# A change to a kernel

A Trainium2 kernel in Tile. Each change is traced through the code before it is run; then its result is given, and at the end why.

## The inputs

From the reference program:

~~~python
D_MODEL = 1024
BATCH = 1
SEQ = 256
DEPTH = 1
CHUNK = 64
PLE_DIM = 256
EPS = 1e-6
D_SGU = 1024
SGU_BLOCK = 128
SGU_HEADS = 8
SGU_HEAD_DIM = D_SGU // SGU_HEADS
D_CONV = 1024
CONV_WIDTH = 31
D_POOL = 1024
POOL_WINDOWS = (2, 4, 8, 16)
POOL_GROUPS = len(POOL_WINDOWS)
POOL_GROUP_DIM = D_POOL // POOL_GROUPS
N_BRANCH = 3
D_IN = 2 * D_SGU + 2 * D_CONV + D_POOL + N_BRANCH * D_MODEL
SPLITS = (2 * D_SGU, 2 * D_SGU + 2 * D_CONV, 2 * D_SGU + 2 * D_CONV + D_POOL)
D_FF = -(-8 * D_MODEL // (3 * 256)) * 256
DEPTH_2 = 2
N_MIXERS = 2
N_RET_LAYERS = (DEPTH_2 + 1) // 2
N_MLA_LAYERS = DEPTH_2 // 2
DN_ALPHA = (2.0 * DEPTH_2) ** 0.25
DN_BETA = (8.0 * DEPTH_2) ** -0.25
LN_EPS = 1e-5
ROPE_BASE = 10000.0
RET_HEADS = 4
RET_DK = D_MODEL // RET_HEADS
RET_DV = 2 * RET_DK
RET_HK = RET_HEADS * RET_DK
RET_HV = RET_HEADS * RET_DV
RET_IN = 2 * RET_HK + 2 * RET_HV
RET_CHUNK = 128
MLA_HEADS = 8
MLA_NOPE = 128
MLA_ROPE = 64
MLA_VDIM = 128
MLA_Q_RANK = 384
def setup_inputs(seed=0):
    out = dict(first_inputs(seed))
    for name, value in second_inputs(seed + 1).items():
        if name != "x":
            out[name + "_2"] = value
    return out
def setup_inputs(seed=0):
    import zlib
    import numpy as np
    out = dict(_drawn_inputs(seed))
    spreads = {}
    factors = {'g_sgu_v': 3.093,
     'b_sgu_v': 7.964,
     'b_dw': 3.241,
     'b_conv_ln': 7.104,
     'ret_gn_g_2': 8.0,
     'ret_gn_b_2': 8.0,
     'mla_q_norm_2': 8.0,
     'mla_kv_norm_2': 8.0,
     'peer_u_2': 2.939}
    for name, (base, spread) in spreads.items():
        noise = np.random.default_rng([zlib.crc32(name.encode()), seed]).standard_normal(out[name].shape)
        drawn = base * np.exp(spread * noise) if base else spread * noise
        out[name] = __import__('jax').numpy.asarray(drawn.astype(out[name].dtype))
    for name, factor in factors.items():
        out[name] = (out[name] * factor).astype(out[name].dtype)
    return out
~~~

## The kernel

This version passes the check below. Parts that the changes do not touch are left out, as marked.

~~~python
import math
from contextlib import ExitStack
import numpy as np
import concourse.bass as bass
import concourse.tile as tile
from concourse import mybir
from concourse._compat import with_exitstack
F32 = mybir.dt.float32
F32R = mybir.dt.float32r
F16 = mybir.dt.float16
I32 = mybir.dt.int32
U32 = mybir.dt.uint32
# ... lines 13 to 15 left out
P = 128
T = 256
D = 1024
KD = D // P
# ... lines 20 to 25 left out
PLAN = [
# ... lines 27 to 32 left out
    ("m_in", 8, 704), ("m_uqr", 3, 512), ("m_uqn", 3, 1024), ("m_kn", 2, 1024),
# ... lines 34 to 57 left out
C1 = float(np.float32(6.28125))
C2 = float(np.float32(0.0019350051879882812))
C3 = float(np.float32(TWO_PI - C1 - C2))
# ... lines 61 to 63 left out
BUD = {"w_conv": 1.25, "w_pin": 1.5, "w_u": 1.5, "w_v": 1.5, "w_gate": 2.4, "w_sgo": 0.9, "w_pgr": 0.0, "w_po": 0.9}
# ... lines 65 to 76 left out
def fused_kernel(ctx: ExitStack, tc: tile.TileContext, a: dict, out: bass.AP):
# ... lines 78 to 116 left out
    def issue_hi(limit):
        while st["hi"] < min(limit, len(units)):
# ... lines 119 to 121 left out
            if (n, i) not in F4:
                hi = wst.tile([P, 1024], F32R, tag="whi", name=f"whi{j}", bufs=AHEAD + 1)
                nc.scalar.activation(out=hi[:, :c], in_=raws[j][:, :c], func=AF.Copy)
# ... lines 125 to 141 left out
    def pump(budget):
        if not bg:
            return
        st["credit"] = min(st["credit"] + budget, 2.0)
# ... lines 146 to 161 left out
                    next(g)
                except StopIteration:
                    gens.remove(g)
                    if g in bg:
                        bg.remove(g)
    def take(name, i):
        j = st["use"]
        assert units[j][:2] == (name, i), (units[j], name, i)
        issue_split(j + 1)
        st["use"] += 1
        return splits.pop(j)
    def weight(name, i, budget=0.0):
        issue_split(st["use"] + 1 + AHEAD)
        w = take(name, i)
        pump(budget)
        return w
    def run_ahead(n=AHEAD):
        issue_split(st["use"] + n)
    def bank(i):
        return ps_big.tile([P, 512], F32, tag=f"bank{i}", name=f"bank{i}")
    def mm3(ps, w, x, start, stop):
        nc.tensor.matmul(ps, w[0], x[0], start=start, stop=False, skip_group_check=True)
        nc.tensor.matmul(ps, w[0], x[1], start=False, stop=False, skip_group_check=True)
        nc.tensor.matmul(ps, w[1], x[0], start=False, stop=stop, skip_group_check=True)
    def steps(stages, n):
        for t in range(n + len(stages) - 1):
            for i, f in enumerate(stages):
                if 0 <= t - i < n:
                    f(t - i)
            yield
    def lin_fm(name, xhl, nk, nf, evac, k0=0, budget=0.0, head=0, produce=None, post=None, i0=0, f_base=0, x32=None):
        def x_of(k):
            return xhl[:, 0, k0 + k, :], xhl[:, 1, k0 + k, :]
        if head:
            ws = [take(name, i0 + i) for i in range(head)]
            pss = [bank(i)[:, :T] for i in range(head)]
            stages = produce if isinstance(produce, list) else [produce] if produce else []
            pipe = steps(stages, nk)
            for _ in range(len(stages) + 1 if stages else 0):
                next(pipe)
            for k in range(nk):
                next(pipe, None)
                s = slice(k * P, (k + 1) * P)
                for i in range(head):
                    if len(ws[i]) == 1:
                        nc.tensor.matmul(pss[i], ws[i][0][:, s], x32[:, k0 + k, :], start=(k == 0), stop=(k == nk - 1), skip_group_check=True)
                    else:
                        mm3(pss[i], (ws[i][0][:, s], ws[i][1][:, s]), x_of(k), k == 0, k == nk - 1)
                if post:
                    post(k)
                if k == HS.get(name, nk - 1):
                    run_ahead(1)
            if post:
                post(None)
        w = None
        for f in range(head, nf):
            ps = ps_mm.tile([P, 512], F32, tag="mm", name="lps")
            for k in range(nk):
                t = f * nk + k
                if t % 8 == 0:
                    w = weight(name, i0 + t // 8, budget)
                s = slice((t % 8) * P, (t % 8 + 1) * P)
                if len(w) == 1:
                    nc.tensor.matmul(ps[:, :T], w[0][:, s], x32[:, k0 + k, :], start=(k == 0), stop=(k == nk - 1), skip_group_check=True)
                else:
                    mm3(ps[:, :T], (w[0][:, s], w[1][:, s]), x_of(k), k == 0, k == nk - 1)
                if t % 8 == 7:
                    issue_hi(st["use"] + 1 + AHEAD)
            if head and f == head:
                if post:
                    post(-1)
                for i in range(head):
                    evac(f_base + i, pss[i])
            evac(f_base + f, ps[:, :T])
    def tm_half(w, ps, o, xh, xl, ncol, first, last):
        n = min(512, ncol - o)
        nc.tensor.matmul(ps[:, :n], xh, w[0][:, o:o + n], start=first, stop=False, skip_group_check=True)
        nc.tensor.matmul(ps[:, :n], xh, w[1][:, o:o + n], start=False, stop=False, skip_group_check=True)
        nc.tensor.matmul(ps[:, :n], xl, w[0][:, o:o + n], start=False, stop=last, skip_group_check=True)
    def keep_warm(n):
# ... lines 242 to 248 stand in the diff
            w = take(name, i0 + k) if k < lead else weight(name, i0 + k, budget)
            if each:
                each(k)
            if mid and k == nk - 2:
                mid(psb)
            if after and k == nk - 1:
                table_ready()
# ... lines 256 to 262 stand in the diff
            keep_warm(warm)
        return psb
    def of_fm(xhl, k0=0):
        return lambda k, b: (xhl[:, 0, k0 + k, b * P:(b + 1) * P], xhl[:, 1, k0 + k, b * P:(b + 1) * P])
    def split_to(hi, lo, y):
        nc.scalar.activation(out=hi, in_=y, func=AF.Copy)
        nc.vector.tensor_tensor(out=lo, in0=y, in1=hi.bitcast(F32), op=ALU.subtract)
    def small(tag, n, dt=F32):
        return sm.tile([P, 8], dt, tag=tag, name=tag)[:, :n]
    def rstd_of(x, n):
        y, t = small("ry", n), small("rt", n)
        nc.vector.tensor_scalar(out=y.bitcast(I32), in0=x.bitcast(I32), scalar1=-0.5, scalar2=0x5F3759DF, op0=ALU.mult, op1=ALU.add)
        for _ in range(3):
            nc.vector.scalar_tensor_tensor(out=t, in0=y, scalar=-0.5, in1=y, op0=ALU.mult, op1=ALU.mult)
            nc.vector.tensor_tensor(out=t, in0=t, in1=x, op=ALU.mult)
            nc.vector.scalar_tensor_tensor(out=y, in0=t, scalar=1.5, in1=y, op0=ALU.add, op1=ALU.mult)
        return y
    nc.vector.memset(eps_t[:, 0:1], EPS1)
    nc.vector.memset(eps_t[:, 1:2], EPS2)
    def table_ready(func=AF.Sqrt):
        nc.scalar.activation(out=small("rt", 1), in_=eps_t[:, 0:1], func=func)
    def rstd_root(v, scale, eps, ahead=False):
        s, x = small("nm", 2), small("rx", 2)
        i = 0 if eps == EPS1 else 1
        nc.scalar.activation(out=s, in_=v, func=AF.Sqrt, scale=scale, bias=eps_t[:, i:i + 1])
        nc.vector.tensor_scalar(out=x, in0=v, scalar1=scale, scalar2=eps, op0=ALU.mult, op1=ALU.add)
        if ahead and GH:
            issue_hi(st["use"] + 3)
        return recip_root(s, x, 2)
    def recip_root(s, x, n):
        y, t = small("ry", n), small("rt", n)
        nc.vector.reciprocal(out=y, in_=s)
        nc.vector.scalar_tensor_tensor(out=t, in0=y, scalar=-0.5, in1=y, op0=ALU.mult, op1=ALU.mult)
        nc.vector.tensor_tensor(out=t, in0=t, in1=x, op=ALU.mult)
        nc.vector.scalar_tensor_tensor(out=y, in0=t, scalar=1.5, in1=y, op0=ALU.add, op1=ALU.mult)
        return y
    def ln_coeffs(rows, eps, root=False, ahead=False):
        return coeffs_of(ln_stats(rows), eps, root, ahead)
    def ln_stats(rows):
        bs = sm.tile([P, 2, 2, 6], F32, tag="bs", name="bs")
        mv = sm.tile([P, 2, 2], F32, tag="mv", name="mv")
        for b in range(2):
            for i, c in enumerate(rows[b]):
                nc.vector.bn_stats(out=bs[:, b, i, :], in_=c)
        for b in range(2):
            nc.vector.bn_aggr(out=mv[:, b, :], in_=bs[:, b, :len(rows[b]), :])
        return mv
    def coeffs_of(mv, eps, root=False, ahead=False):
        x, nm = small("rx", 2), small("nm", 2)
        if root:
            r = rstd_root(mv[:, :, 1], 1.0, eps, ahead)
        else:
            nc.vector.tensor_scalar(out=x, in0=mv[:, :, 1], scalar1=eps, scalar2=None, op0=ALU.add)
            r = rstd_of(x, 2)
        nc.vector.scalar_tensor_tensor(out=nm, in0=mv[:, :, 0], scalar=-1.0, in1=r, op0=ALU.mult, op1=ALU.mult)
        return r, nm
    def rms_coeff(rows, n, eps, junk):
        ss, x = sm.tile([P, 2, 2], F32, tag="ss", name="ss"), small("rx2", 2)
        for b in range(2):
            for i, c in enumerate(rows[b]):
                nc.scalar.activation(out=junk[:, :c.shape[-1]], in_=c, func=AF.Square, accum_out=ss[:, i, b:b + 1])
        if len(rows[0]) == 2:
            nc.vector.tensor_tensor(out=x, in0=ss[:, 0, :], in1=ss[:, 1, :], op=ALU.add)
        else:
            x = ss[:, 0, :]
        return rstd_root(x, 1.0 / n, eps, ahead=True)
    def transposes(src, k, ps):
        for b in range(2):
            nc.tensor.transpose(ps[:, b * P:(b + 1) * P], src[:, b, k * P:(k + 1) * P], ident)
    def ax():
        return ps_ax.tile([P, 512], F32, tag="ax", name="ax")
    def diags(r, pool):
        dgs = []
        for b in range(2):
            dg = pool.tile([P, P], F32, tag="dg", name="dg", bufs=2)
            nc.vector.tensor_scalar(out=dg, in0=ident, scalar1=r[:, b:b + 1], scalar2=None, op0=ALU.mult)
            dgs.append(dg)
        return dgs
    def spread(dgs, dst):
        ps = ax()
        for b in range(2):
            nc.tensor.matmul(ps[:, b * P:(b + 1) * P], ones, dgs[b], start=True, stop=True, skip_group_check=True)
        nc.vector.tensor_copy(out=dst, in_=ps[:, :T])
    def add_alpha_h(psb, h):
        for k in range(KD):
            for b in range(2):
                nc.tensor.matmul(psb[b][k // 4][:, (k % 4) * P:(k % 4 + 1) * P], h[:, k, b * P:(b + 1) * P], C("alphai"),
                                 start=False, stop=False, skip_group_check=True)
# ... lines 351 to 356 left out
    class LnTail:
        def __init__(self, y, g, b_, h, hl):
            self.y, self.g, self.b_, self.h, self.hl = y, g, b_, h, hl
        def after(self, psb):
            r, nm = ln_coeffs(psb, EPS2, root=True, ahead=True)
            for h in range(2):
                s_ = slice(512 * h, 512 * h + 512)
                nc.vector.tensor_scalar(out=self.y[:, 1, s_], in0=psb[1][h], scalar1=r[:, 1:2], scalar2=nm[:, 1:2], op0=ALU.mult, op1=ALU.add)
                nc.scalar.activation(out=self.y[:, 0, s_], in_=psb[0][h], func=AF.Identity, scale=r[:, 0:1], bias=nm[:, 0:1])
# ... lines 366 to 369 left out
        def split(self, k):
            if k in HA:
                nc.scalar.activation(out=self.hl[:, 0, k, :], in_=self.h[:, k, :], func=AF.Copy)
# ... lines 373 to 375 left out
    def sincos(ang, sn, cs, pool, n, c1=0.9, c2=1.2):
# ... lines 377 to 384 left out
        nc.vector.tensor_scalar(out=ang, in0=ang, scalar1=float(np.float32(3.1415925)), scalar2=float(np.float32(-3.1415925)), op0=ALU.min, op1=ALU.max)
# ... lines 386 to 416 left out
    def sq_mm(sq, k, ssp):
        for b in range(2):
            nc.tensor.matmul(ssp[:, b:b + 1], sq[:, b * P:(b + 1) * P], ones[:, 0:1], start=(k == 0 and b == 0), stop=(k == KD - 1),
                             skip_group_check=True)
# ... lines 421 to 433 left out
    for k in range(2):
        for b in range(2):
            nc.tensor.matmul(ssp[:, b:b + 1], gates[:, k, b * P:(b + 1) * P], ones[:, 0:1], start=(k == 0 and b == 0), stop=(k == 1),
                             skip_group_check=True)
# ... lines 438 to 443 left out
    def pr_x(k):
        nc.vector.scalar_tensor_tensor(out=hn32[:, k, :], in0=xT[:, k, :], scalar=V("g_mix_pre", k), in1=bA, op0=ALU.mult, op1=ALU.mult)
        nc.scalar.activation(out=hl[:, 0, k, :], in_=hn32[:, k, :], func=AF.Copy)
# ... lines 447 to 454 left out
    def tmp(pool, name):
        return pool.tile([P, T], F32, tag="sig", name=name, bufs=2)
    def ev_conv(f, ps):
        c = f // 2
        if f % 2 == 0:
            s = tmp(mx, "sig")
# ... lines 461 to 479 left out
    def conv_stats():
        bs = sm.tile([P, 32], F32, tag="cbs", name="cbs", bufs=1)[:, 0:24].rearrange("p (b g s) -> p b g s", b=2, g=2)
        for g in range(2):
# ... lines 483 to 486 left out
            for b in range(2):
# ... lines 488 to 492 left out
                nc.scalar.activation(out=acct[:, g, b, :], in_=ps, func=AF.Copy)
# ... lines 494 to 505 left out
    lin_fm("w_conv", hl, KD, 16, ev_conv, head=2, produce=[pr_x, pr_x2], budget=BUD["w_conv"], x32=hn32)
# ... lines 507 to 516 left out
    psb = lin_tm("w_pin", of_fm(hl), KD, budget=BUD["w_pin"])
    for b in range(2):
        for o in (0, 512):
            nc.scalar.activation(out=pin[:, b, o:o + 512], in_=psb[b][o // 512], func=AF.Copy)
# ... lines 521 to 523 left out
    lin_fm("w_u", hl, KD, 8, ev_u, budget=BUD["w_u"])
    psb = lin_tm("w_v", of_fm(hl), KD, budget=BUD["w_v"])
    v = mx.tile([P, 2, 1024], F32, tag="v", name="v")
    for b in range(2):
        for o in (0, 512):
            nc.scalar.activation(out=v[:, b, o:o + 512], in_=psb[b][o // 512], func=AF.Gelu_apprx_tanh)
    hl2 = mx.tile([P, 2, KD, T], F32R, tag="hl2", name="hl2")
    def sgu():
# ... lines 532 to 547 left out
        for h in range(8):
            ps = bank(2 + h % 2)
            for b in range(2):
                nc.tensor.matmul(ps[:, b * P:(b + 1) * P], v[:, b, h * P:(h + 1) * P], wsT[:, h, :], start=True, stop=True, skip_group_check=True)
            yield None
            t = tmp(mx, "sgt")
# ... lines 554 to 562 left out
    lin_fm("w_gate", hl, KD, 24, ev_gate, budget=BUD["w_gate"], x32=hn32)
    drain_bg(g_sgu)
    def mk_branch(gi, first, last=None):
        def ev(f, ps):
# ... lines 567 to 572 left out
            t = tmp(mx, "brt")
# ... lines 574 to 582 left out
    def ev_sgo(f, ps):
        br_s(f, ps)
        p2 = ax()
        s_ = slice(f * P, (f + 1) * P)
        nc.tensor.matmul(p2[:, 0:T], pin[:, 0, s_], band[:, f // 2, 0:T], start=True, stop=False, skip_group_check=True)
        nc.tensor.matmul(p2[:, P:T], pin[:, 1, s_], band[:, f // 2, T:T + P], start=False, stop=True, skip_group_check=True)
        nc.scalar.activation(out=hl3[:, 0, f, :], in_=p2[:, :T], func=AF.Copy)
        nc.vector.tensor_tensor(out=hl3[:, 1, f, :], in0=p2[:, :T], in1=hl3[:, 0, f, :].bitcast(F32), op=ALU.subtract)
    lin_fm("w_sgo", hl2, KD, 8, ev_sgo, budget=BUD["w_sgo"])
    hl4 = mx.tile([P, 2, KD, T], F32R, tag="hl2", name="hl4")
    def ev_pgr(c, ps):
        nc.scalar.activation(out=hl4[:, 0, c, :], in_=ps, func=AF.Copy, scale=V("s_pool", c))
        nc.vector.scalar_tensor_tensor(out=hl4[:, 1, c, :], in0=ps, scalar=V("s_pool", c), in1=hl4[:, 0, c, :].bitcast(F32),
                                       op0=ALU.mult, op1=ALU.subtract)
    for gi in range(4):
        for f in range(2):
            c = 2 * gi + f
            gp = bank(c % 4)[:, :T]
            for k in range(2):
# ... lines 602 to 604 left out
                s = slice((t % 8) * P, (t % 8 + 1) * P)
# ... lines 606 to 609 left out
    lin_fm("w_po", hl4, KD, 8, mk_branch(2, False), budget=BUD["w_po"])
# ... lines 611 to 614 left out
        ps = ax()
# ... lines 616 to 623 left out
    class RmsTail:
        def __init__(self, y, junk, g, h_in, h_out):
            self.y, self.junk, self.g, self.h_in, self.h_out = y, junk, g, h_in, h_out
        def after(self, psb):
            r = rms_coeff(psb, D, EPS1, self.junk)
            for h in range(2):
                s_ = slice(512 * h, 512 * h + 512)
                nc.vector.tensor_scalar(out=self.y[:, 1, s_], in0=psb[1][h], scalar1=r[:, 1:2], scalar2=None, op0=ALU.mult)
                nc.scalar.activation(out=self.y[:, 0, s_], in_=psb[0][h], func=AF.Copy, scale=r[:, 0:1])
# ... lines 633 to 641 left out
    lin_tm("w_out", of_fm(hl5), KD, after=rt1.after, warm=WRM)
# ... lines 643 to 645 left out
    def pr_ffn(k):
        nc.scalar.activation(out=hl[:, 0, k, :], in_=h1[:, k, :], func=AF.Copy, scale=V("g_ffn_pre", k))
# ... lines 648 to 665 left out
    def ev_ff(f, ps):
# ... lines 667 to 680 left out
        else:
            nc.vector.tensor_tensor(out=t, in0=t, in1=held["s"], op=ALU.mult)
            nc.scalar.activation(out=fhl[:, 0, j, :], in_=t, func=AF.Copy)
# ... lines 684 to 690 left out
    def tables():
# ... lines 692 to 701 left out
        yield from sincos(ang, sn, cs, ff, T)
# ... lines 703 to 716 left out
        for hd in range(5):
# ... lines 718 to 740 left out
    lin_tm("w_fo", of_fm(fhl), NFF, after=rt2.after, budget=1.2)
# ... lines 742 to 744 left out
    def ev_ple(i):
        nc.scalar.activation(out=pple[:, 2 * i:2 * i + 2, :].rearrange("p a t -> p (a t)"), in_=pps[i], func=AF.Copy)
    for f in range(8):
        for k in range(2):
# ... lines 749 to 754 left out
            s = slice((t % 8) * P, (t % 8 + 1) * P)
# ... lines 756 to 783 left out
    def ev_qk(f, ps):
        t = rt.tile([P, T], F32, tag="qkx", name="qkx", bufs=4)
        nc.scalar.activation(out=t, in_=ps, func=AF.Copy, scale=1.0 if f < 8 else 1.0 / 16.0)
# ... lines 787 to 838 left out
    for hf in range(2):
        psb = lin_tm("r_v", of_fm(hl), KD, i0=8 * hf, each=rv_each if hf else None)
        for b in range(2):
            for o in (0, 512):
                dst = vr[:, b, hf * 1024 + o:hf * 1024 + o + 512]
                if o == 0:
                    nc.scalar.activation(out=dst, in_=psb[b][o // 512], func=AF.Copy)
                else:
                    nc.vector.tensor_copy(out=dst, in_=psb[b][o // 512])
        if hf == 0:
            for hd in range(4):
                ps = ax()
                for mb in range(2):
                    for k in range(2):
                        nc.tensor.matmul(ps[:, mb * T:(mb + 1) * T], kr[:, 2 * hd + k, mb * P:(mb + 1) * P], qr[:, 2 * hd + k, :],
                                         start=(k == 0), stop=(k == 1), skip_group_check=True)
# ... lines 855 to 857 left out
        for hd, y0, at in RSCH:
# ... lines 859 to 861 left out
        for hd, y0, at in RSCH:
# ... lines 863 to 870 left out
    lin_tm("r_o", of_fm(yhl), 16, mid=lambda psb: add_alpha_h(psb, hre), after=lt.after, warm=WRM)
    NCAND = 80
    NEG = -3.0e38
    def peer(layer, hl, lt, hm, scope, after_of, mid_of=None, beside_v=()):
# ... lines 875 to 879 left out
        def open_x():
# ... lines 881 to 893 left out
            def scratch(shape, dt=F32):
                n = int(np.prod(shape))
# ... lines 896 to 903 left out
        def ev_q(f, ps):
# ... lines 905 to 909 left out
            nc.scalar.activation(out=q, in_=ps, func=AF.Copy)
# ... lines 911 to 917 left out
        def score(f):
            q = box.pop(("q", f))
            p2 = ax()
            for b in range(2):
                nc.tensor.matmul(p2[:, b * P:(b + 1) * P], q[:, b * P:(b + 1) * P], box["keys"][:, f, :], start=True, stop=True, skip_group_check=True)
            nc.scalar.activation(out=box["sc"][:, :, f, :], in_=p2[:, :T].rearrange("p (b k) -> p b k", b=2), func=AF.Copy)
            done["s"] = f + 1
        def topk():
# ... lines 926 to 953 left out
            for b in range(2):
# ... lines 955 to 964 left out
                for h0 in range(0, 8, 2):
# ... lines 966 to 973 left out
                    if h0 in (0, 4):
                        c = h0 // 4
                        nc.scalar.activation(out=big[2 * c], in_=tiv[:, :, c, :].unsqueeze(3).to_broadcast(B16), func=AF.Copy)
# ... lines 977 to 1017 left out
                bs = slice(b * P, (b + 1) * P)
                for i, dst in enumerate((i1h, i2h)):
                    nc.scalar.activation(out=dst[:, bs, :], in_=twice(ps[:, i * P:(i + 1) * P]), func=AF.Copy)
# ... lines 1021 to 1024 left out
            nc.vector.tensor_reduce(out=sm, in_=gt, axis=AX.X, op=ALU.add)
# ... lines 1026 to 1035 left out
            nc.scalar.activation(out=gh, in_=twice(ps[:, :T]), func=AF.Copy)
            nc.vector.tensor_tensor(out=gl, in0=twice(ps[:, :T]), in1=gh, op=ALU.subtract)
            yield 0.8
        lin_fm(f"p_q{layer}", hl, KD, 16, ev_q, head=2, produce=[lt.rows, lt.split], budget=1.2)
# ... lines 1040 to 1044 left out
        def g_onehot():
# ... lines 1046 to 1048 left out
            ts_ = slice(4 * n, 4 * n + 4)
# ... lines 1050 to 1061 left out
        def g_mm():
# ... lines 1063 to 1065 left out
            for j in range(4):
                s = slice(j * P, (j + 1) * P)
                nc.tensor.matmul(ps[:, s], oh_[:, j, :], o1[:, j, :], start=True, stop=False, skip_group_check=True)
                nc.tensor.matmul(ps[:, s], ol[:, j, :], o1[:, j, :], start=False, stop=True, skip_group_check=True)
            gps[n] = ps
            gst["mm"] += 1
        def g_evac():
            n = gst["ev"]
            ps = gps.pop(n).rearrange("p (t i) -> p i t", t=4)
            ts_ = slice(4 * n, 4 * n + 4)
# ... lines 1076 to 1078 left out
            if d < P:
                nc.scalar.activation(out=X[:, d:, ts_], in_=ps[:, d:, :], func=AF.Copy, scale=SC)
# ... lines 1081 to 1101 left out
        for e in range(P):
            w = take(f"p_u{layer}", e)
            ps = bank(e % 4) if e < P - 4 else ps_mm.tile([P, 512], F32, tag="mm", name="ups")
            for k in range(KD):
                s = slice(k * P, (k + 1) * P)
                mm3(ps[:, :T], (w[0][:, s], w[1][:, s]), (hl[:, 0, k, :], hl[:, 1, k, :]), k == 0, k == KD - 1)
            if e < 3:
                score(13 + e)
            more = 0
            if gst["mm"] < gst["oh"]:
                g_mm()
                more = 1
            if e == 92:
                drain_bg()
            prev[e] = ps
            def beside():
                if bg:
                    pump(1.3)
                    gst["e0"] = e + 1
                elif gst["oh"] < min(NG, NG * (1.0 - max(0.0, (P - 4 - e) / (P - 4 - gst["e0"])) ** 1.15)):
                    g_onehot()
            if e > 0:
                finish(e - 1, more, beside)
            else:
                beside()
            run_ahead(2)
        finish(P - 1, 0)
        while gst["ev"] < NG:
            if gst["ev"] < gst["mm"]:
                g_evac()
            if gst["mm"] < gst["oh"]:
                g_mm()
            if gst["oh"] < NG:
                g_onehot()
        h_ = keep.tile([P, KD, T], F32, tag="hl", name="hre")
        nc.gpsimd.dma_start(out=h_, in_=box["hsp"])
        cs_ = {}
        def prep(e):
            if e >= P or e in cs_:
                return
            ch = pp.tile([P, T], F32R, tag="o1", name="ch", bufs=2)
            cl = pp.tile([P, T], F32R, tag="ohh", name="cl", bufs=2)
            split_to(ch, cl, X[:, e, :])
            cs_[e] = (ch, cl)
        prep(0)
        last = {}
        def each(k):
            if k == 64 and mid_of:
                mid_of(X)
            prep(k + 1)
        def x_of(k, b):
            ch, cl = cs_[k]
            return ch[:, b * P:(b + 1) * P], cl[:, b * P:(b + 1) * P]
        def mid(psb):
            add_alpha_h(psb, h_)
            last["after"] = after_of(X)
        bg.extend(beside_v)
        lin_tm(f"p_v{layer}", x_of, P, each=each, mid=mid, budget=0.6, after=lambda psb: last["after"](psb), warm=0 if layer else WRM)
        return box["PE"], X
    hl2_box = {}
    def after0(X):
        flat = X.rearrange("p a b -> p (a b)")
        y = flat[:, 0:2048].rearrange("p (b f) -> p b f", b=2)
        hm_ = X[:, 8:16, :]
        hl_ = new_hl()
        hl2_box["lt"] = LnTail(y, "lf_g0", "lf_b0", hm_, hl_)
        hl2_box["hl"], hl2_box["hm"] = hl_, hm_
        return hl2_box["lt"].after
    sc2 = keep.tile([P, 144], F32, name="sc2")[:, 0:128].rearrange("p (a b o f) -> p a b o f", a=2, b=2, o=1)
    sn2, cs2 = sc2[:, 0], sc2[:, 1]
    def angles():
        nc.gpsimd.dma_start(out=posc, in_=a["posc"])
        posf = eps_t[:, 2:4]
        ang = keep.tile([P, 64], F32, name="angm")
        for _ in range(16):
            yield None
        nc.vector.tensor_copy(out=posf, in_=posc)
        for b in range(2):
            nc.vector.tensor_scalar(out=ang[:, b * 32:(b + 1) * 32], in0=C("invf64"), scalar1=posf[:, b:b + 1], scalar2=None, op0=ALU.mult)
        yield 2.5
        yield from sincos(ang, sn2.rearrange("p b o f -> p (b o f)"), cs2.rearrange("p b o f -> p (b o f)"), keep, 64, 2.5, 2.5)
    PE0, X = peer(0, hl, lt, hm, [RT, TB], after0, beside_v=[angles()])
    lt, hl, hm = hl2_box["lt"], hl2_box["hl"], hl2_box["hm"]
    pipe = steps([lt.rows, lt.split], KD)
    def x_of_m(k, b):
        if b == 0:
# ... lines 1188 to 1194 stand in the diff
    ml = ML.enter_context(tc.tile_pool(name="ml", bufs=1))
    hm = ml.tile([P, KD, T], F32, name="hm")
# ... lines 1197 to 1206 stand in the diff
        ps = ax()
        transposes(cqk, k, ps)
        g = V("q_norm", k) if k < 3 else V("kv_norm", k - 3)
        nc.scalar.activation(out=cqhl[:, 0, k, :], in_=ps[:, :T], func=AF.Copy, scale=g)
        nc.vector.scalar_tensor_tensor(out=cqhl[:, 1, k, :], in0=ps[:, :T], scalar=g, in1=cqhl[:, 0, k, :].bitcast(F32),
                                       op0=ALU.mult, op1=ALU.subtract)
    for k in range(3):
        cq_t(k)
    mjunk = ml.tile([P, 512], F32, name="mjunk")
    rqs = ml.tile([P, 16], F32, name="rqs")[:, 0:2]
    SCL = 192.0 ** -0.5
    ss, x4 = small("ss4", 4), small("x4", 4)
    def lat_norm(k):
        if k == 0:
            for b in range(2):
                nc.scalar.activation(out=mjunk[:, 0:256], in_=kvr[:, b, 0:256], func=AF.Square, accum_out=ss[:, b:b + 1])
            for b in range(2):
                nc.scalar.activation(out=mjunk[:, 0:384], in_=cqk[:, b, 0:384], func=AF.Square, accum_out=ss[:, 2 + b:3 + b])
        if k == LK:
            for o, n in ((0, 256), (2, 384)):
                nc.vector.tensor_scalar(out=x4[:, o:o + 2], in0=ss[:, o:o + 2], scalar1=1.0 / n, scalar2=EPS2, op0=ALU.mult, op1=ALU.add)
            nc.scalar.activation(out=ss, in_=x4, func=AF.Sqrt)
            r = recip_root(ss, x4, 4)
            for b in range(2):
                nc.vector.tensor_scalar(out=cqk[:, b, 384:640], in0=kvr[:, b, 0:256], scalar1=r[:, b:b + 1], scalar2=None, op0=ALU.mult)
# ... lines 1232 to 1240 stand in the diff
    def rope_tm(src, dst, c, s, tmp, cost):
        x1, x2 = src[:, :, 0:32], src[:, :, 32:64]
        for (p1, p2, o, op) in ((c, s, 0, ALU.subtract), (s, c, 32, ALU.add)):
            t = tmp()
            nc.vector.tensor_tensor(out=dst[:, :, o:o + 32], in0=x1, in1=p1, op=ALU.mult)
            nc.vector.tensor_tensor(out=t, in0=x2, in1=p2, op=ALU.mult)
            nc.vector.tensor_tensor(out=dst[:, :, o:o + 32], in0=dst[:, :, o:o + 32], in1=t, op=op)
            yield cost
# ... lines 1249 to 1263 stand in the diff
            nc.scalar.activation(out=qrT[:, k, :], in_=ps[:, :T], func=AF.Copy)
            if k % 2:
                yield 1.0
    def ev_q(f, ps):
        if f in (F3, F3 + 1):
            cq_t(3 if f == F3 else 4)
        nc.scalar.activation(out=qnT[:, f, :], in_=ps, func=AF.Copy)
    def ev_k(f, ps):
        nc.scalar.activation(out=knT[:, f, :], in_=ps, func=AF.Copy)
    bg.append(ropes())
    lin_fm("m_uqn", cqhl, 3, 8, ev_q, budget=MB[0])
    lin_fm("m_kn", cqhl, 2, 8, ev_k, k0=3, budget=MB[1])
    drain_bg()
    hre = ml.tile([P, KD, T], F32, name="hre")
    nc.gpsimd.dma_start(out=hre, in_=hsp)
    vm = ml.tile([P, 2, 1024], F32, name="vm")
    ohl = ml.tile([P, 2, 8, T], F32R, name="ohl")
# ... lines 1281 to 1293 stand in the diff
        for b in range(2):
            nc.scalar.activation(out=pr[:, b, :], in_=ps[:, b * T:(b + 1) * T], func=AF.Exp, scale=rqs[:, b:b + 1], bias=mxv[:, b:b + 1],
                                 accum_out=sv[:, b:b + 1])
        nc.vector.reciprocal(out=sv, in_=sv)
        for b in range(2):
            nc.vector.tensor_scalar(out=pr[:, b, :], in0=pr[:, b, :], scalar1=sv[:, b:b + 1], scalar2=None, op0=ALU.mult)
        pr_t[hd] = pr
    def att_trans(hd):
        pr = pr_t.pop(hd)
        pt = ml.tile([P, 2, T], F32, tag="pt", name="pt", bufs=2)
        ps = ax()
        for kb in range(2):
            for b in range(2):
                nc.tensor.transpose(ps[:, kb * T + b * P:kb * T + (b + 1) * P], pr[:, b, kb * P:(kb + 1) * P], ident)
        nc.vector.tensor_copy(out=pt.rearrange("p a b -> p (a b)"), in_=ps)
        pt_t[hd] = pt
    def att_out(hd):
        pt = pt_t.pop(hd)
        ps = ax()
        for kb in range(2):
            nc.tensor.matmul(ps[:, :T], vm[:, kb, hd * P:(hd + 1) * P], pt[:, kb, :], start=(kb == 0), stop=(kb == 1))
        nc.scalar.activation(out=ohl[:, 0, hd, :], in_=ps[:, :T], func=AF.Copy)
        nc.vector.tensor_tensor(out=ohl[:, 1, hd, :], in0=ps[:, :T], in1=ohl[:, 0, hd, :].bitcast(F32), op=ALU.subtract)
    att_scores(0)
    psb = lin_tm("m_v", of_fm(cqhl, 3), 2, each=lambda k: k and att_scores(1))
    for b in range(2):
        for o in (0, 512):
            if o:
                nc.scalar.activation(out=vm[:, b, o:o + 512], in_=psb[b][o // 512], func=AF.Copy)
            else:
                nc.vector.tensor_copy(out=vm[:, b, o:o + 512], in_=psb[b][o // 512])
    att_trans(0)
    att_scores(2)
    att_trans(1)
    att_out(0)
    def att_each(k):
        if k + 3 < 8:
            att_scores(k + 3)
        if k + 2 < 8:
            att_trans(k + 2)
        if k + 1 < 8:
            att_out(k + 1)
    yl = ml.tile([P, 2, 1024], F32, name="yl")
    hl = new_hl()
    lt = LnTail(yl, "lm_g1", "lm_b1", hm, hl)
    lin_tm("m_o", of_fm(ohl), 8, each=att_each, mid=lambda psb: add_alpha_h(psb, hre), after=lt.after, warm=WRM)
    def gb_of(X):
        return X.rearrange("p a b -> p (a b)")[:, 2048:4096].rearrange("p (b f) -> p b f", b=2)
    def mid1(X):
        nc.gpsimd.dma_start(out=gb_of(X), in_=a["gb_last"])
    def after1(X):
        flat = X.rearrange("p a b -> p (a b)")
        y = flat[:, 0:2048].rearrange("p (b f) -> p b f", b=2)
        gb = gb_of(X)
        def after(psb):
            r, nm = ln_coeffs(psb, EPS2, root=True, ahead=True)
            for h in range(2):
                for b in range(2):
                    s = slice(512 * h, 512 * h + 512)
                    nc.scalar.activation(out=y[:, b, s], in_=psb[b][h], func=AF.Identity, scale=r[:, b:b + 1], bias=nm[:, b:b + 1])
                    nc.vector.tensor_tensor(out=y[:, b, s], in0=y[:, b, s], in1=gb[:, 0, s], op=ALU.mult)
                    nc.vector.tensor_tensor(out=y[:, b, s], in0=y[:, b, s], in1=gb[:, 1, s], op=ALU.add)
                    nc.sync.dma_start(out=out[b * P:(b + 1) * P, s], in_=y[:, b, s])
        return after
    PE1, X = peer(1, hl, lt, hm, [ML], after1, mid1)
    PE1.close()
def _fm_tiles(w):
    K, F = w.shape
    t = w.reshape(K // P, P, F // P, P).transpose(2, 0, 1, 3).reshape(-1, P, P)
    return t.reshape(-1, 8, P, P).transpose(0, 2, 1, 3).reshape(-1, P, 1024)
def _cols(v):
    return np.asarray(v).reshape(-1, P).T
def _constants():
    f = np.float32
    c = {}
    c["ident"] = np.eye(P, dtype=f)
    c["ones"] = np.ones((P, P), f)
    c["alphai"] = (np.eye(P) * ALPHA).astype(f)
    inv = f(10000.0) ** (-np.arange(0, 256, 2, dtype=f) / f(256))
    c["invf"] = inv.astype(f).reshape(P, 1)
    t = np.arange(T)
    band = [((t[None] >= t[:, None]) & (t[None] < t[:, None] + w)) / np.minimum(t + 1, w).astype(f) - np.eye(T) for w in WINDOWS]
    c["band"] = np.stack([np.concatenate([b[:P], b[P:, P:]], axis=1) for b in band], 1).astype(f)
    m = np.arange(T).reshape(2, P).T[:, :, None]
    n = np.arange(T)[None, None, :]
    c["rf"] = np.maximum(n - m, 0).astype(f).reshape(P, -1)
    c["rb"] = np.maximum(m - n, 0).astype(f).reshape(P, -1)
    inv = f(10000.0) ** (-np.arange(0, 64, 2, dtype=f) / f(64))
    c["invf64"] = np.tile(inv.astype(f), (P, 1))
    return {"cst": np.concatenate([c[n_] for n_, _ in CSTS], axis=1).astype(f), "band": c["band"],
            "rfb": np.concatenate([c["rf"], c["rb"]], axis=1)}
def _layout(i):
    i = {k: np.asarray(v) for k, v in i.items()}
    a = {}
    a["xT"] = i["x"].reshape(T, KD, P).transpose(2, 1, 0)
    a["pT"] = i["p"].reshape(T, 2, P).transpose(2, 1, 0)
    w = i["w_in"][0]
    u, v = w[:, 0:1024], w[:, 1024:2048]
    ca, cg = _fm_tiles(w[:, 2048:3072]), _fm_tiles(w[:, 3072:4096])
    a["w_conv"] = np.stack([cg, ca], 1).reshape(16, P, 1024)
    a["w_gate"] = _fm_tiles(w[:, 5120:8192])
    a["w_u"] = _fm_tiles(u)
    a["w_v"] = v.reshape(8, P, 1024)
    a["w_pin"] = w[:, 4096:5120].reshape(8, P, 1024)
    a["w_sgo"] = _fm_tiles(i["w_sgu_out"][0])
    a["w_pgr"] = i["w_pool"][0].reshape(4, 2, P, 2, P).transpose(0, 3, 1, 2, 4).reshape(2, 8, P, P).transpose(0, 2, 1, 3).reshape(2, P, 1024)
    a["w_po"] = _fm_tiles(i["w_pool_out"][0])
    a["w_co"] = _fm_tiles(i["w_conv_out"][0])
    a["w_ple"] = _fm_tiles(i["w_ple"][0])
    a["w_out"] = i["w_out"][0].reshape(8, P, 1024)
    fi = i["w_ffn_in"][0]
    fg, fu = _fm_tiles(fi[:, :NFF * P]), _fm_tiles(fi[:, NFF * P:])
    a["w_fi"] = np.stack([fg, fu], 1).reshape(2 * NFF, P, 1024)
    a["w_fo"] = i["w_ffn_out"][0].reshape(NFF, P, 1024)
    a["w_pleg"] = _fm_tiles(i["w_ple_gate"][0])
    rw = i["ret_w_in_2"][0]
    a["r_qk"] = _fm_tiles(rw[:, :2048])
    a["r_v"] = rw[:, 2048:4096].reshape(8, P, 2, 1024).transpose(2, 0, 1, 3).reshape(16, P, 1024)
    a["r_g"] = _fm_tiles(rw[:, 4096:])
    a["r_o"] = i["ret_w_out_2"][0].reshape(16, P, 1024)
    for l in range(2):
        a[f"p_q{l}"] = _fm_tiles(i["peer_w_q_2"][l])
# ... lines 1416 to 1422 stand in the diff
    kv = i["mla_w_ukv_2"][0].reshape(256, 8, 256)
    a["m_kn"] = _fm_tiles(kv[:, :, :128].reshape(256, 1024))
    a["m_v"] = kv[:, :, 128:].reshape(2, P, 1024)
    a["m_o"] = i["mla_w_out_2"][0].reshape(8, P, 1024)
    a["w_sT"] = i["w_sgu_s"][0].transpose(2, 0, 1)
    a["b_s"] = np.broadcast_to(i["b_sgu_s"][0][None], (P, 8, P))
    a["gb_last"] = np.broadcast_to(np.stack([i["ln_ffn_g_2"][1], i["ln_ffn_b_2"][1]])[None], (P, 2, 1024))
    pos = i["positions_2"].reshape(T)
    a["pos"] = np.broadcast_to(pos[None], (P, T))
    a["posc"] = pos.reshape(2, P).T
    v = {
        "g_mix_pre": _cols(i["g_mix_pre"][0]),
        "w_dw": i["w_dw"][0, :, 0].reshape(CONV_W, KD, P).transpose(2, 1, 0).reshape(P, -1),
        "b_dw": _cols(i["b_dw"][0]), "g_conv": _cols(i["g_conv_ln"][0]), "b_conv": _cols(i["b_conv_ln"][0]),
        "s_pool": _cols(i["s_pool"][0]), "g_ffn_pre": _cols(i["g_ffn_pre"][0]),
        "gn_g": _cols(i["ret_gn_g_2"][0]), "gn_b": _cols(i["ret_gn_b_2"][0]),
        "q_norm": _cols(i["mla_q_norm_2"][0]), "kv_norm": _cols(i["mla_kv_norm_2"][0]),
        "lm_g0": _cols(i["ln_mix_g_2"][0]), "lm_b0": _cols(i["ln_mix_b_2"][0]),
        "lf_g0": _cols(i["ln_ffn_g_2"][0]), "lf_b0": _cols(i["ln_ffn_b_2"][0]),
        "lm_g1": _cols(i["ln_mix_g_2"][1]), "lm_b1": _cols(i["ln_mix_b_2"][1]),
        "lgd": np.broadcast_to(i["ret_log1m_decay_2"][0].reshape(1, 8), (P, 8)),
        "g_mix_post": _cols(i["g_mix_post"][0]), "g_ffn_post": _cols(i["g_ffn_post"][0]),
        "g_sv": _cols(i["g_sgu_v"][0]), "b_sv": _cols(i["b_sgu_v"][0]),
    }
    a["vec"] = np.concatenate([v[n] for n, _ in VECS], axis=1)
    a.update(_constants())
    a["io"] = np.tile(np.concatenate([np.arange(P, dtype=np.float16), np.repeat(np.arange(16, dtype=np.float16), 16)]), (P, 1))
    return {k: np.ascontiguousarray(x) for k, x in a.items()}
def kernel(**inputs):
    import concourse.bacc as _bacc
    import concourse.tile as _tile
    from concourse import mybir as _mybir
    from concourse.bass_utils import run_bass_kernel_spmd as _run
    nc = _bacc.Bacc("TRN2", target_bir_lowering=False, num_devices=1)
    arrays, aps = {}, {}
    for name, arr in _layout(inputs).items():
        arrays[f"in_{name}_dram"] = arr
        aps[name] = nc.dram_tensor(f"in_{name}_dram", arr.shape, _mybir.dt.from_np(arr.dtype), kind="ExternalInput").ap()
    o = nc.dram_tensor("out_0_dram", (T, D), F32, kind="ExternalOutput").ap()
    with _tile.TileContext(nc) as tc:
        fused_kernel(tc, aps, o)
    r = _run(nc, [arrays], core_ids=[0])
    return r.results[0]["out_0_dram"].reshape(1, T, D)
~~~

## The check

Each version is built for the chip and then run in the instruction-level simulator with its race detector on. The run must end, and the outputs must be finite and agree with the reference within bounds. A version can fail by a data race, a semaphore race, a deadlock, NaN or inf, wrong values, a read of memory that it has not written, or a refusal by the build. The simulator fills memory that was never written with NaN and refuses most reads of bytes that still belong to an earlier tile. Tile gives a tile its slot at its first write; tiles of one tag take their slots in the order in which the code first writes them, while other ready work may be reordered; a deadlock over slots is found when the kernel is built.

## Change 1, to the kernel above

~~~diff
--- before.py
+++ after.py
@@ -242,7 +242,7 @@
         ps = ax()
         for _ in range(n):
             nc.tensor.matmul(ps[:, 0:384], idle[:, 0:P], idle, start=True, stop=True, skip_group_check=True)
-    def lin_tm(name, x_of, nk, ncol=1024, i0=0, budget=0.0, mid=None, after=None, psb=None, each=None, lead=0, warm=0):
+    def lin_tm(name, x_of, nk, ncol=1024, i0=0, budget=0.0, mid=None, after=None, psb=None, each=None, lead=0, warm=0, half=512):
         if psb is None:
             psb = [[bank(0), bank(1)], [bank(2), bank(3)]]
         for k in range(nk):
@@ -256,7 +256,7 @@
             for b in range(2):
                 xs = x_of(k, b)
                 for h, ps in enumerate(psb[b]):
-                    tm_half(w, ps, 512 * h, *xs, ncol, k == 0, k == nk - 1)
+                    tm_half(w, ps, half * h, *xs, min(ncol, half * (h + 1)), k == 0, k == nk - 1)
         if after:
             after(psb)
         if warm:
@@ -1188,7 +1188,7 @@
             for _ in range(1 if k else 4):
                 next(pipe, None)
         return of_fm(hl)(k, b)
-    psb = lin_tm("m_in", x_of_m, KD, ncol=704, lead=2)
+    psb = lin_tm("m_in", x_of_m, KD, ncol=704, lead=2, half=320)
     hsp = spill(hm)
     PE0.close()
     ML = ExitStack()
@@ -1197,10 +1197,9 @@
     cqk = ml.tile([P, 2, 640], F32, name="cqk")
     kvr = ml.tile([P, 2, 320], F32, name="kvr")
     for b in range(2):
-        nc.vector.tensor_copy(out=cqk[:, b, 0:384], in_=psb[b][0][:, 0:384])
+        nc.vector.tensor_copy(out=cqk[:, b, 0:384], in_=psb[b][1][:, 0:384])
     for b in range(2):
-        nc.scalar.activation(out=kvr[:, b, 0:128], in_=psb[b][0][:, 384:512], func=AF.Copy)
-        nc.scalar.activation(out=kvr[:, b, 128:320], in_=psb[b][1][:, 0:192], func=AF.Copy)
+        nc.scalar.activation(out=kvr[:, b, :], in_=psb[b][0][:, 0:320], func=AF.Copy)
     ml.tile([P, 112], F32, name="gap3")
     cqhl = ml.tile([P, 2, 5, T], F32R, name="cqhl")
     def cq_t(k):
@@ -1232,9 +1231,10 @@
             nc.vector.tensor_scalar(out=rqs, in0=r[:, 2:4], scalar1=SCL, scalar2=None, op0=ALU.mult)
     psq = [bank(0), bank(1)]
     lin_tm("m_uqr", of_fm(cqhl), 3, ncol=512, psb=[[x] for x in psq], each=lat_norm)
-    kro = ml.tile([P, 2, 2, 64], F32, name="kro")
+    kro = ml.tile([P, 2, 2, 2, 64], F32, name="kro")
+    nc.gpsimd.memset(kro, 0.0)
     qro = ml.tile([P, 2, 8, 64], F32, name="qro")
-    krT = ml.tile([P, T], F32, name="krT")
+    krT = ml.tile([P, 2, T], F32, name="krT")
     qrT = ml.tile([P, 4, T], F32, name="qrT")
     qnT = ml.tile([P, 8, T], F32, name="qnT")
     knT = ml.tile([P, 8, T], F32, name="knT")
@@ -1249,15 +1249,16 @@
     def ropes():
         def tmp(n):
             return lambda: ml.tile([P, 8, 32], F32, tag="ropet", name="ropet", bufs=2)[:, :n, :]
-        yield from rope_tm(kvr[:, :, 256:320], kro[:, :, 0, :], cs2[:, :, 0, :], sn2[:, :, 0, :], tmp(2), 0.4)
-        nc.vector.tensor_copy(out=kro[:, :, 1, :], in_=kro[:, :, 0, :])
+        yield from rope_tm(kvr[:, :, 256:320], kro[:, :, 0, 0, :], cs2[:, :, 0, :], sn2[:, :, 0, :], tmp(2), 0.4)
+        nc.vector.tensor_copy(out=kro[:, :, 1, 1, :], in_=kro[:, :, 0, 0, :])
         for b in range(2):
             c, s = (x[:, b, :, :].to_broadcast([P, 8, 32]) for x in (cs2, sn2))
             yield from rope_tm(psq[b].rearrange("p (h f) -> p h f", h=8), qro[:, b], c, s, tmp(8), 1.0)
         yield None
         ps = ax()
-        transposes(kro.rearrange("p b c f -> p b (c f)"), 0, ps)
-        nc.scalar.activation(out=krT, in_=ps[:, :T], func=AF.Copy)
+        for c in range(2):
+            transposes(kro.rearrange("p b c h f -> p b (c h f)"), c, ps[:, c * T:(c + 1) * T])
+        nc.scalar.activation(out=krT.rearrange("p c t -> p (c t)"), in_=ps, func=AF.Copy)
         for k in range(4):
             ps = ax()
             transposes(qro.rearrange("p b h f -> p b (h f)"), k, ps)
@@ -1281,13 +1282,12 @@
     pr_t, pt_t = {}, {}
     def att_scores(hd):
         pr = ml.tile([P, 2, T], F32, tag="pr", name="pr", bufs=2)
-        rs = slice(64 * (hd % 2), 64 * (hd % 2) + 64)
         ps = ps_mm.tile([P, 512], F32, tag="mm", name="aps")
         for b in range(2):
             o = ps[:, b * T:(b + 1) * T]
             qs = slice(b * P, (b + 1) * P)
             nc.tensor.matmul(o, qnT[:, hd, qs], knT[:, hd, :], start=True, stop=False, skip_group_check=True)
-            nc.tensor.matmul(o, qrT[rs, hd // 2, qs], krT[rs, :], start=False, stop=True, skip_group_check=True)
+            nc.tensor.matmul(o, qrT[:, hd // 2, qs], krT[:, hd % 2, :], start=False, stop=True, skip_group_check=True)
         mxv, sv = small("mxv", 2), small("sv", 2)
         nc.vector.tensor_reduce(out=mxv, in_=ps.rearrange("p (b k) -> p b k", b=2), axis=AX.X, op=ALU.max)
         nc.vector.scalar_tensor_tensor(out=mxv, in0=mxv, scalar=-1.0, in1=rqs, op0=ALU.mult, op1=ALU.mult)
@@ -1416,7 +1416,7 @@
         a[f"keys{l}"] = i["peer_sub_keys_2"][l].reshape(16, P, P).transpose(2, 0, 1)
         a[f"p_u{l}"] = i["peer_u_2"][l].reshape(P, P, KD, P).transpose(0, 3, 2, 1).reshape(P, P, 1024)
         a[f"p_v{l}"] = i["peer_v_2"][l].reshape(P, P, 1024)
-    a["m_in"] = i["mla_w_in_2"][0].reshape(8, P, 704)
+    a["m_in"] = np.roll(i["mla_w_in_2"][0], 320, axis=1).reshape(8, P, 704)
     uq = i["mla_w_uq_2"][0].reshape(384, 8, 192)
     a["m_uqr"] = uq[:, :, 128:].reshape(3, P, 512)
     a["m_uqn"] = _fm_tiles(uq[:, :, :128].reshape(384, 1024))
~~~

### Trace

1. The diff, hunk by hunk.
 - `lin_tm` gains `half=512`. `tm_half` now receives offset `half * h` and limit `min(ncol, half * (h + 1))`. This touches tags bank0 to bank3.
 - The `m_in` call passes `half=320` with `ncol=704`.
 - `cqk` is filled from `psb[b][1][:, 0:384]`, and `kvr` from `psb[b][0][:, 0:320]` in one ScalarE copy per b.
 - `kro` grows to [P,2,2,2,64] and gets a GpSimd memset. `krT` grows to [P,2,T].
 - `ropes` writes two diagonal blocks of `kro`, transposes twice into one `ax` bank, and copies 512 columns.
 - `att_scores` drops `rs` and uses all 128 partitions of `qrT` and `krT[:, hd % 2, :]`.
 - `_layout` rolls the columns of `m_in` by 320.

2. The default callers of `lin_tm`. With `half=512, ncol=1024`, h=0 gives o=0 and limit 512, and `n = min(512, ncol - o)` is 512. h=1 gives o=512, limit 1024, n=512. This matches the former columns. `m_uqr` has `ncol=512` and one bank per b, so h=0 gives limit 512 and n=512. These callers are unchanged.

3. The roll. The old column order was 384 query-latent columns, then 320 others (256 kv latent and 64 rope), as the removed copies show: `[:, 384:512]` and `psb[b][1][:, 0:192]` filled `kvr`. `np.roll(..., 320, axis=1)` sends column j to (j+320) mod 704. Column 0 goes to 320 and column 383 to 703. Column 384 goes to 0 and column 703 to 319. So the kv group is at 0:320 and the query group at 320:704. The layout agrees with the new copies, and the reshape to (8,128,704) is unaffected.

4. The `m_in` matmuls with `half=320`. For h=0, o=0 and the limit is min(704, 320) = 320, so n = min(512, 320) = 320. Weight columns 0:320 go to `ps[:, :320]` of bank0 (b=0) and bank2 (b=1). The `kvr` copy reads exactly 0:320 there, so that half is complete.
 For h=1, o=320 and the limit is min(704, 320*2) = min(704, 640) = 640. Then n = min(512, 640 - 320) = 320. Weight columns 320:640 go to `ps[:, :320]` of bank1 and bank3. Is there a later call that adds columns 640:704? `for h, ps in enumerate(psb[b])` has two entries only, so none. Every k from 0 to 7 uses the same n: k=0 with start, k=3 accumulating, k=7 with stop. The last 64 columns of the weight are never multiplied.

5. The consumer. `nc.vector.tensor_copy(out=cqk[:, b, 0:384], in_=psb[b][1][:, 0:384])` reads 384 columns of bank1 (b=0) and bank3 (b=1). The writers cover 0:320, so 320:384 is 64 fp32 columns, 256 bytes per partition, with no writer under this tile. Can another writer fill them? `psb` is created inside `lin_tm` by `bank(0)` to `bank(3)`, fresh tiles of those tags. The call passes no `mid`, `after`, `each` or `warm`, so `keep_warm` is not involved, and it writes an `ax` bank anyway. `x_of_m` advances `pipe`, whose stages are `lt.rows` and `lt.split`; those lines are partly left out, but they are not handed `psb`. The tile handles belong to this call only.

6. What the 64 columns hold. The previous user of tags bank0 to bank3 is `lin_tm(f"p_v{layer}", ...)` in `peer(0, ...)`, with ncol 1024, so it wrote all 512 columns of each bank. The new tiles take over that slot at their first write, the k=0 matmul. By the Trainium skill's PSUM page, a first matmul clears written bits over the whole bank and quadrants but leaves bytes it does not write as old data. So 320:384 still holds the p_v sums of an earlier tile. The check refuses a read like this one, a VectorE copy of bytes that belong to an earlier tile, and this read is unconditional: the copy's only producer is the short matmul group. No reordering can supply the columns.

7. Remaining places: `kro`. The memset zeroes all 512 floats per partition before `rope_tm` writes `kro[:, :, 0, 0, :]` and the copy writes `kro[:, :, 1, 1, :]`. GpSimd touches SBUF only here. The overlap with VectorE writes is ordered by tracked dependencies. All 512 floats are therefore written before the transposes read them.

8. `krT`. For c=0, `transposes(..., 0, ps[:, 0:T])` takes columns 0:128 of each b: h=0 holds the key and h=1 zeros. For c=1, columns 128:256 hold zeros then the key. The results fill 512 fp32 columns, exactly one 2 KiB bank. The copy to `krT` flattened is 512 wide on both sides. Both halves are written before use.

9. `att_scores`. `qrT[:, hd // 2, qs]` has an even head in rows 0:64 and an odd head in rows 64:128. hd=0 uses `krT[:, 0, :]`, so rows 64:128 multiply zero; hd=1 uses `krT[:, 1, :]`, so rows 0:64 multiply zero. hd=7 uses `qrT[:, 3]` and `krT[:, 1]`. The products equal the former half-partition ones. The contraction is 128 rows and the output is 256 columns per b.

10. Space. `kro` and `krT` grow by 1024 bytes each per partition, 2 KiB in `ml`. The printed `ml` tiles come to roughly 107 KiB, and the pool opens after `PE0.close()` releases a scope whose X view alone is 128*256*4 = 128 KiB. The full total rests on left-out lines, but nothing printed points at an overflow.

11. Weighing. The attention rewrite and the column roll hold up. The split does not: 2*320 = 640 is short of 704, so the `cqk` copy reads 64 columns of bank1 and bank3 that its own tile never wrote. This is certain on every schedule. It precedes any effect on values, because the read itself is refused; were it tolerated, stale sums would give wrong values. The forecast is a refused read at the first `cqk` copy.

Verdict before the run: it reads memory that it has not written, or goes out of bounds (chance of passing: 3 in 100).

### Result

The version read memory that it had not written, or went out of bounds.

~~~text
RuntimeError: Attempt to read data for psum tensor bank1_17560 (id: 519) accessed memory that's potentially conflicting with
  - bank1_14656 (line 181, id: 514)
~~~

## Trying a fix

Steps 4 to 6 found it: bank1_17560 (id 519) is the `m_in` tile read by the `cqk` copy past column 320, and bank1_14656 (id 514, line 181) is the earlier owner. The repair must make the second bank's limit `ncol`, giving 384 columns.

~~~diff
--- before.py
+++ after.py
@@ -257,5 +257,5 @@
                 xs = x_of(k, b)
                 for h, ps in enumerate(psb[b]):
-                    tm_half(w, ps, half * h, *xs, min(ncol, half * (h + 1)), k == 0, k == nk - 1)
+                    tm_half(w, ps, half * h, *xs, ncol if h else min(ncol, half), k == 0, k == nk - 1)
         if after:
             after(psb)
~~~

For `m_in` the first bank keeps columns 0:320 and the second takes 320:704, exactly the 384 that `cqk` reads. Calls with `half=512` keep their 512-column pieces, and the one-bank `m_uqr` call keeps its limit of 512. No tile grows. The remaining risk is a fault in the later `kro` and `krT` path, which the refused read could have hidden; its shapes, zero blocks and bank width check out, so a pass is likely. Chance of passing: 92 in 100.

The patched version passed the check.

The patched version passed, which confirms the column limit as the fault; it was not run on a chip. The patch cures it: the second bank now gets all 384 columns that the `cqk` copy reads, with no added order and every part of the change kept. The column roll and the `kro` and `krT` rewrite passed along with it, though no run tested them alone. No other printed call passes a `half`.

## Why change 1 failed

The deciding rule is the check's own: most reads of bytes that still belong to an earlier tile are refused, and the `cqk` copy's is one of them. Before the change, `tm_half` took `min(512, ncol - o)` columns, which for the second bank is `704 - 512`, or 192, and the copies read 0:512 of the first bank and 0:192 of the second.

A chip would be harmed: per the Trainium skill's PSUM page, bytes a matmul does not write keep their old data, so 64 query-latent columns would be stale sums (not run).

The trace in hindsight. Steps 4 to 6 decided it and hold. Step 6's naming of the `p_v` call as the earlier owner is likely, since the message gives only a tile name, an id and a line number; left-out lines could hold another bank1 user. Step 10's space total rested on left-out lines; the patched version, which differs only in the limit, settles that it fits. That pass also bears out, in the simulator, the column roll of step 3 and the `kro`, `krT` and `att_scores` rewrite of steps 7 to 9.

To carry over. When a fixed split of a matmul's output columns becomes a parameter, compute offset and width for each bank with the new value and check that the widths sum to the column count and cover every column the later copies read.
